# A change to a kernel

A Trainium2 kernel in raw Bass. Each change is traced through the code before it is run; then its result is given, and at the end why.

## The inputs

From the reference program:

~~~python
D_MODEL = 1024
BATCH = 1
SEQ = 1024
DEPTH = 1
DEC_BATCH = 8
DEC_SEQ = 8
PAST_LEN = 1024
PAGE_SIZE = 128
HEAD_DIM = 64
NSA_HEADS = 8
NSA_KV_HEADS = 2
NSA_GROUP = NSA_HEADS // NSA_KV_HEADS
CMP_BLOCK = 32
CMP_STRIDE = 16
CMP_HIDDEN = 2 * HEAD_DIM
SEL_BLOCK = 64
N_SELECT = 16
WINDOW = 512
FOX_HEADS = 8
N_BUCKETS = 32
MAX_DISTANCE = 128
D_FF = 2816
CONV_W = 3
PLE_DIM = 256
Q_BLOCK = 128
ALPHA = (2.0 * DEPTH) ** 0.25
BETA = (8.0 * DEPTH) ** -0.25
LN_EPS = 1e-5
NSA_Q_W = NSA_HEADS * HEAD_DIM
NSA_KV_W = NSA_KV_HEADS * HEAD_DIM
NSA_GATE_W = NSA_HEADS * 3
FOX_W = FOX_HEADS * HEAD_DIM
IN_SPLITS = (NSA_Q_W, 6 * NSA_KV_W, NSA_GATE_W, FOX_W, FOX_W, FOX_W, FOX_HEADS, D_MODEL, D_MODEL)
D_IN = sum(IN_SPLITS)
kernel_name = "hybrid_nsa_fox_decoder_step"
~~~

The reference program's inputs, by name, type and shape:

~~~text
x_prompt: float32 [1, 1024, 1024]
x_sample: float32 [8, 8, 1024]
p_prompt: float32 [1, 1, 1024, 256]
p_sample: float32 [1, 8, 8, 256]
cache_fox_kv: float32 [1, 80, 128, 2, 8, 64]
cache_fox_logf: float32 [1, 80, 128, 8]
cache_nsa_kv: float32 [1, 80, 128, 4, 2, 64]
state_nsa_win: float32 [1, 8, 512, 2, 2, 64]
state_ffn_conv: float32 [1, 8, 2, 2816]
page_table: int32 [8, 8]
w_in: float32 [1, 1024, 4896]
b_forget: float32 [1, 8]
nsa_cmp_pe: float32 [1, 2, 32, 64]
nsa_cmp_w1: float32 [1, 2, 32, 64, 128]
nsa_cmp_w2: float32 [1, 2, 128, 64]
rel_bias: float32 [32, 8]
w_branch_a: float32 [1, 512, 1024]
w_branch_b: float32 [1, 512, 1024]
w_out: float32 [1, 1024, 1024]
ln1_g: float32 [1, 1024]
ln1_b: float32 [1, 1024]
ln2_g: float32 [1, 1024]
ln2_b: float32 [1, 1024]
w_ffn_up: float32 [1, 1024, 2816]
w_ffn_gate: float32 [1, 1024, 2816]
ffn_conv_w: float32 [1, 3, 2816]
ffn_conv_b: float32 [1, 2816]
w_ffn_down: float32 [1, 2816, 1024]
w_ple: float32 [1, 256, 1024]
w_ple_gate: float32 [1, 1024, 1024]
~~~

## The kernel

This version passes the check below. Parts that the changes do not touch are left out, as marked.

~~~python
from contextlib import ExitStack
import concourse.bass as bass
from concourse import mybir
F32 = mybir.dt.float32
I32 = mybir.dt.int32
ALU = mybir.AluOpType
ACT = mybir.ActivationFunctionType
P = 128
D = 1024
KD = D // P
T = 1024
NREQ, TQ = 8, 8
# ... lines 13 to 15 left out
R = T + NREQ * TQ
NT = (R + P - 1) // P
RP = NT * P
NTP = T // P
HD = 64
# ... lines 21 to 23 left out
WINDOW = 512
SEL = 64
DFF = 2816
NFF = DFF // P
PLE = 256
ALPHA = 2.0 ** 0.25
# ... lines 30 to 40 left out
BLOCKS = ((0, 363), (363, 363), (726, R - 726))
# ... lines 42 to 46 left out
class Core:
    def __init__(self, nc, dram, ctx):
        self.nc, self.dram, self.ctx, self.live = nc, dram, ctx, []
        self.ps = ctx.enter_context(nc.psum_tensor("ps", [P, 8, 512], F32))
        self.bank = self.ps[:].rearrange("p b n -> p (b n)")
    def sems(self, *names):
        new = [self.nc.alloc_semaphore(name=n) for n in names]
        self.live += new
        return new
# ... lines 56 to 59 left out
    def scratch(self, name, shape):
        return self.nc.dram_tensor(name, shape, F32, kind="Internal").ap()
def project_rows(k, keep, io):
    nc, ps, bank = k.nc, k.ps, k.bank
    with ExitStack() as local:
        def sb(name, shape):
            return local.enter_context(nc.sbuf_tensor(name, shape, F32))
# ... lines 67 to 81 left out
        block = local.enter_context(nc.Block())
# ... lines 83 to 187 left out
def bias_tile(io, h, masked, first, rows, width):
    row = io["bias_rows"][h if isinstance(h, int) else bass.ds(h, 1)]
    return bass.AP(row.tensor, row.offset + (NDIST if masked else 0) + DIST0 + first, [[2 * NDIST - 1, rows], [1, width]])
def forget_and_bias(k, keep, io):
    nc, ps, bank = k.nc, k.ps, k.bank
    with ExitStack() as local:
        def sb(name, shape):
            return local.enter_context(nc.sbuf_tensor(name, shape, F32))
# ... lines 196 to 209 left out
        block = local.enter_context(nc.Block())
# ... lines 211 to 229 left out
        def _(pool):
            nc.gpsimd.memset(table[32:33, :], NEG).then_inc(table_set, 1)
            nc.gpsimd.memset(ones[:], 1.0).then_inc(table_set, 1)
        @block.tensor
        def _(pe):
            pe.wait_ge(bias_in, 48)
            pe.wait_ge(table_set, 2)
            for n, (s, w_) in enumerate(pieces):
                pe.matmul(ps[0:8, 3 + n, 0:w_], table[:], onehot[:, s:s + w_], start=True, stop=True).then_inc(table_ready, 1)
            pe.wait_ge(logf_done, 1)
            for i in range(NT):
                mm = pe.transpose(ps[0:8, i // 4, (i % 4) * P:(i % 4 + 1) * P], logf[:, i, :], keep.ident[:])
            mm.then_inc(logf_turned, 1)
        @block.scalar
        def _(act):
            for n, (s, w_) in enumerate(pieces):
                act.wait_ge(table_ready, n + 1)
                nc.scalar.copy(rev[:, s:s + w_], ps[0:8, 3 + n, 0:w_]).then_inc(rev_done, 1)
            act.wait_ge(z_done, 3)
            nc.scalar.activation(e[:], neg_abs[:], ACT.Exp).then_inc(act_done, 1)
            act.wait_ge(act_done, 1)
            nc.scalar.activation(ln[:], e[:], ACT.Ln, bias=1.0).then_inc(act_done, 1)
            nc.scalar.activation(keep.gates[:], keep.gates[:], ACT.Sigmoid).then_inc(act_done, 1)
            act.wait_ge(logf_turned, 1)
            nc.scalar.copy(keep.logfT[:], bank[0:8, 0:RP]).then_inc(logfT_done, 1)
# ... lines 255 to 280 left out
def project_queries(k, keep, io):
    nc, ps, bank = k.nc, k.ps, k.bank
# ... lines 283 to 288 left out
        block = local.enter_context(nc.Block())
        @block.sync
        def _(sp):
            with sp.Fori(0, NG) as g:
                sp.wait_ge(nsa_saved, g + 1)
                for kvh in range(NKVH):
                    sp.dma_start(w_nsa[:, :, kvh * HD:(kvh + 1) * HD],
                                 w_in[:, :, bass.ds(C_NQ + kvh * NG * HD + g * HD, HD)]).then_inc(wn_in, 16)
                sp.wait_ge(fox_saved, g + 1)
                sp.dma_start(w_fox[:], w_in[:, :, bass.ds(C_FQ + g * P, P)]).then_inc(wf_in, 16)
        @block.tensor
        def _(pe):
            with pe.Fori(0, NG) as g:
                for base, w, w_there, per, ready, saved in ((0, w_nsa, wn_in, 32, nsa_ready, nsa_saved),
                                                            (QUERY_BLOCKS, w_fox, wf_in, 16, fox_ready, fox_saved)):
                    pe.wait_ge(w_there, per * g + per)
                    pe.wait_ge(saved, g + 1)
                    for b in range(QUERY_BLOCKS):
                        for c in range(KD):
                            mm = pe.matmul(ps[:, base + b, 0:QUERY_N], w[:, c, :], keep.xT[:, c, b * QUERY_N:(b + 1) * QUERY_N],
                                           start=(c == 0), stop=(c == KD - 1))
                    mm.then_inc(ready, 1)
        @block.scalar
        def _(act):
            act.sem_inc(nsa_saved, 1)
            with act.Fori(0, NG) as g:
                act.wait_ge(nsa_ready, g + 1)
                nc.scalar.activation(keep.qT[:, bass.ds(g, 1), :].rearrange("p o (b n) -> p (o b) n", b=QUERY_BLOCKS),
                                     ps[:, 0:QUERY_BLOCKS, 0:QUERY_N],
                                     ACT.Copy, scale=SCALE).then_inc(nsa_saved, 1)
        @block.vector
        def _(dve):
            dve.sem_inc(fox_saved, 1)
            with dve.Fori(0, NG) as g:
                dve.wait_ge(fox_ready, g + 1)
                nc.vector.tensor_scalar(keep.qfT[:, bass.ds(g, 1), :].rearrange("p o (b n) -> p (o b) n", b=QUERY_BLOCKS),
                                        ps[:, QUERY_BLOCKS:2 * QUERY_BLOCKS, 0:QUERY_N], SCALE, None, ALU.mult).then_inc(fox_saved, 1)
# ... lines 326 to 336 left out
        self.bias = sb("cmp_bias" + tag, [P, 2])
# ... lines 338 to 355 left out
        mm = pe.matmul(out[0:CMP_N, HD + h * HD:HD + (h + 1) * HD], cw.hid[:, 1, h, :], cw.w2[:, 1, :], start=True, stop=True)
    return mm
def compress_prompt(k, keep, io):
    nc, ps, bank = k.nc, k.ps, k.bank
    with ExitStack() as local:
        def sb(name, shape):
            return local.enter_context(nc.sbuf_tensor(name, shape, F32))
# ... lines 363 to 368 left out
        block = local.enter_context(nc.Block())
        @block.sync
        def _(sp):
            load_compressor(sp, io, cw, cw_in)
            src = io["o_nsa_kv"][0:T, 0:256].rearrange("(r q two) (c d) -> r two q c d", q=P, two=2, d=HD)
            for r in range(4):
                for par in range(2):
                    sp.dma_start(raw[:, r, :, par, :], src[r, par]).then_inc(raw_in, 16)
# ... lines 377 to 393 left out
        def _(act):
            for c in (0, 2):
                act.wait_ge(raw_turned, c + 1)
                nc.scalar.copy(cw.rawT[:, c, :], ps[:, 0, :]).then_inc(rawT_a, 1)
            act.wait_ge(hid_ready, 1)
            act.wait_ge(pb_saved, 1)
            for kv in range(2):
                nc.scalar.activation(cw.hid[:, kv].rearrange("p h n -> p (h n)"),
                                     ps[:, 3, kv * 2 * CMP_N:(kv + 1) * 2 * CMP_N], ACT.Gelu_apprx_tanh,
                                     bias=cw.bias[:, kv:kv + 1]).then_inc(hid_saved, 1)
        @block.vector
        def _(dve):
            dve.wait_ge(pb_ready, 1)
            nc.vector.tensor_copy(cw.bias[:], ps[:, 2, 0:2]).then_inc(pb_saved, 1)
            for c in (1, 3):
                dve.wait_ge(raw_turned, c + 1)
                nc.vector.tensor_copy(cw.rawT[:, c, :], ps[:, 1, :]).then_inc(rawT_b, 1)
            dve.wait_ge(kcvc_ready, 1)
            nc.vector.tensor_copy(keep.kcT[:, 0:CMP_N], ps[:, 4, 0:CMP_N]).then_inc(kcvc_saved, 1)
            nc.vector.tensor_copy(keep.vc[0:CMP_N, :], ps[0:CMP_N, 4, HD:HD + P]).then_inc(kcvc_saved, 1)
class Unit:
    def __init__(self, n, i, half, branch):
        self.n, self.i, self.half, self.branch = n, i, half, branch
        self.group = 2 * i + half
        if branch == CMP:
            self.k0, self.width = 0, 8 * i + 7
        elif branch == WIN:
            t0 = max(0, i - WINDOW // P)
# ... lines 422 to 424 left out
        self.tiles = [(self.k0 // P + j, s, w) for j, (s, w) in enumerate(split(self.width, P))]
# ... lines 426 to 429 left out
def prompt_attention(k, keep, io):
    nc, ps, bank = k.nc, k.ps, k.bank
    with ExitStack() as local:
        def sb(name, shape):
            return local.enter_context(nc.sbuf_tensor(name, shape, F32))
# ... lines 435 to 458 left out
        block = local.enter_context(nc.Block())
        @block.sync
        def _(sp):
            sp.dma_start(causal[:], io["c_causal"]).then_inc(mask_in, 16)
            sp.wait_ge(io["toeplitz_done"], 16 * 8)
            with sp.Fori(0, NG) as g:
                for half in range(2):
                    sp.dma_start(bias_slc[:, half, :], bias_tile(io, half * NG + g, False, P - T, P, T)).then_inc(bias_in, 16)
                    sp.dma_start(bias_win[:, half, :], bias_tile(io, half * NG + g, True, -WINDOW, P, WINDOW + P)).then_inc(bias_in, 16)
                    row = io["neg_sums"][bass.ds(2 * g + half, 1), :]
                    sp.dma_start(bias_fox[:, half, :], bass.AP(row.tensor, row.offset, [[0, P], [1, T]])).then_inc(bias_in, 16)
                sp.wait_ge(logits_ready, NU * g + NU)
                sp.sem_inc(sp_passed, 1)
# ... lines 472 to 571 left out
        def _(dve):
            def logits(g, u):
                dve.wait_ge(scores_ready, NU * g + u.n + 1)
                dve.sem_inc(dve_passed, 1)
                dst = probs[:, u.n % 3, 0:u.width]
# ... lines 577 to 587 left out
                if u.branch == SLC:
                    bias = bias_slc[:, u.half, T - u.width:T]
                elif u.branch == WIN:
                    bias = bias_win[:, u.half, WINDOW + P - u.width:WINDOW + P]
                else:
                    first = T - P + 31 - u.i * P
                    bias = bias_slc[:, u.half, first:first + 16 * (u.width - 1) + 1:16]
                nc.vector.tensor_tensor_reduce(dst, scores_psum(u), bias, -1.0, FLOOR, ALU.add, ALU.min,
                                               nmax[:, u.n % 4, 0:1]).then_inc(logits_ready, 1)
            def scale(g, n):
# ... lines 598 to 665 left out
def request_attention(k, keep, io):
    nc, ps, bank = k.nc, k.ps, k.bank
    KEYS = PAST + TQ
    with ExitStack() as local:
        def sb(name, shape, dt=F32):
            return local.enter_context(nc.sbuf_tensor(name, shape, dt))
# ... lines 672 to 710 left out
        F, W, C, S = 0, 1, 2, 3
# ... lines 712 to 714 left out
        block = local.enter_context(nc.Block())
# ... lines 716 to 758 left out
        def _(pool):
            for t in (q_nsa, q_fox):
                nc.gpsimd.memset(t[:], 0.0).then_inc(set_ready, 1)
            nc.gpsimd.memset(one[:], 1.0).then_inc(set_ready, 1)
            nc.gpsimd.memset(zero[:], 0.0).then_inc(set_ready, 1)
        @block.tensor
        def _(pe):
# ... lines 766 to 772 left out
            with pe.Fori(0, NREQ) as b:
                state = {"n": 0}
                def saved(n):
                    pe.wait_ge((act_saved, dve_saved)[n % 2], (NTURN // 2) * b + n // 2 + 1)
                def turn(name, items):
                    n = state["n"]
                    assert TURNS[n] == name
                    if n >= 2:
                        saved(n - 2)
                        pe.sem_inc(pe_noted, 1)
                    for rows, cols, src in items:
                        kk = src.shape[0]
                        mm = pe.transpose(ps[0:rows, n % 2, cols[0]:cols[1]], src, keep.ident[0:kk, 0:kk])
                    mm.then_inc(turned, 1)
                    state["n"] += 1
# ... lines 788 to 836 left out
                for c in range(4):
                    for j in range(9):
                        kk = P if j < 8 else TQ
# ... lines 840 to 870 left out
        def _(act):
            act.wait_ge(pb_ready, 1)
            nc.scalar.copy(cw.bias[:], ps[:, 7, 0:2]).then_inc(pb_saved, 1)
            act.wait_ge(pb_saved, 1)
            with act.Fori(0, NREQ) as b:
                def save(name, dst, src, scale=1.0):
                    n = TURNS.index(name)
                    assert n % 2 == 0
                    act.wait_ge(turned, NTURN * b + NTURN + n + 1)
                    nc.scalar.activation(dst, src, ACT.Copy, scale=scale).then_inc(act_saved, 1)
# ... lines 881 to 891 left out
                for kv in range(2):
                    nc.scalar.activation(cw.hid[:, kv].rearrange("p h n -> p (h n)"),
                                         ps[:, 5, kv * 2 * CMP_N:(kv + 1) * 2 * CMP_N], ACT.Gelu_apprx_tanh,
                                         bias=cw.bias[:, kv:kv + 1]).then_inc(hid_saved, 1)
# ... lines 896 to 907 left out
        def _(dve):
            dve.sem_inc(out_saved, 2)
# ... lines 910 to 912 left out
            with dve.Fori(0, NREQ) as b:
                state = {"n": 0}
                def step(ins):
                    state["n"] += 1
                    ins.then_inc(dve_step, 1)
                    dve.wait_ge(dve_step, STEPS * b + state["n"])
                def save(name, dst, src):
                    n = TURNS.index(name)
                    assert n % 2 == 1
                    dve.wait_ge(turned, NTURN * b + NTURN + n + 1)
                    nc.vector.tensor_copy(dst, src).then_inc(dve_saved, 1)
                def logits(j, dst, scores, bias):
                    dve.wait_ge(scores_ready, 4 * b + j + 1)
                    dve.sem_inc(dve_noted, 1)
# ... lines 927 to 943 left out
                dve.wait_ge(turned, NTURN * b + NTURN + n1 + 1)
                nc.vector.tensor_scalar(neg_c[:, 512:1024], ps[0:8, 1, :], -1.0, None, ALU.mult).then_inc(dve_saved, 1)
                dve.wait_ge(dve_saved, (NTURN // 2) * b + 1)
                dve.wait_ge(act_saved, (NTURN // 2) * b + 1)
                nc.vector.tensor_tensor_scan(neg_c[:], one[:].broadcast_to([8, KEYS]), neg_c[:], 0.0, ALU.mult, ALU.add).then_inc(neg_c_ready, 1)
# ... lines 949 to 955 left out
                nc.vector.tensor_copy(vc[0:CMP_N, :], ps[0:CMP_N, 6, HD:HD + P]).then_inc(kcvc_saved, 1)
# ... lines 957 to 962 left out
                nc.vector.tensor_scalar(p_fox[:], p_fox[:], coef[:, F:F + 1], None, ALU.mult).then_inc(scaled, 1)
                save("p_fox_new", pT_fox[0:TQ, 8, :], ps[0:TQ, 1, 0:64])
                over_sum(C)
                nc.vector.tensor_scalar(p_cmp_n[:, 0:CMP_N], p_cmp[:, 0:CMP_N], coef[:, C:C + 1], None, ALU.mult).then_inc(scaled, 1)
                dve.wait_ge(scaled, 5 * b + 2)
                nc.vector.tensor_scalar(p_cmp_g[:, 0:CMP_N], p_cmp_n[:, 0:CMP_N],
                                        gates[:, bass.ds(b, 1), CMP:CMP + 1].rearrange("p o j -> p (o j)"), None, ALU.mult).then_inc(scaled, 1)
                over_sum(W, WIN)
                nc.vector.tensor_scalar(p_win[:], p_win[:], coef[:, W:W + 1], None, ALU.mult).then_inc(scaled, 1)
                dve.wait_ge(out_ready, 2 * b + 3)
                dve.sem_inc(dve_noted, 1)
                for h in range(2):
                    rows = slice(h * HD, (h + 1) * HD)
                    ins = nc.vector.tensor_copy(keep.qfT[rows, :, tok],
                                                ps[rows, 5, 0:64].rearrange("p (c x) -> p c x", c=4)[:, :, h * 8:h * 8 + 8])
                ins.then_inc(out_saved, 1)
# ... lines 979 to 986 left out
                dve.wait_ge(turned, NTURN * b + NTURN + TURNS.index("p_fox_new") + 1)
# ... lines 988 to 995 left out
                nc.vector.tensor_scalar(p_slc[:], p_slc[:], coef[:, S:S + 1], None, ALU.mult).then_inc(scaled, 1)
                save("p_slc_new", pT_slc[0:TQ, 8, :], ps[0:TQ, 1, 0:64])
                dve.wait_ge(out_ready, 2 * b + 4)
                dve.sem_inc(dve_noted, 1)
                for h in range(2):
                    rows = slice(h * HD, (h + 1) * HD)
                    ins = nc.vector.tensor_copy(keep.qT[rows, :, tok],
                                                ps[rows, 6, h * 32:(h + 1) * 32].rearrange("p (g t) -> p g t", t=TQ))
                ins.then_inc(out_saved, 1)
                assert state["n"] == STEPS
def merge_branches(k, keep, io):
    nc, ps, bank = k.nc, k.ps, k.bank
    with ExitStack() as local:
        def sb(name, shape):
            return local.enter_context(nc.sbuf_tensor(name, shape, F32))
# ... lines 1011 to 1014 left out
        w_there = k.sems("merge_w0_in", "merge_w1_in")
        products, sig_done, half_done, merged = k.sems("merge_products", "merge_sig", "merge_half", "merged_done")
        w_in = io["w_in"][0].rearrange("(k p) f -> p k f", p=P)
        w_a = io["w_branch_a"][0].rearrange("(h g d) f -> h d g f", h=NKVH, d=HD)
        w_b = io["w_branch_b"][0].rearrange("(c p) f -> p c f", p=P)
        block = local.enter_context(nc.Block())
        @block.sync
        def _(sp):
            with sp.Fori(0, KD // 2) as c2:
                for e in range(2):
                    cols = bass.ds((2 * c2 + e) * P, P)
                    sp.wait_ge(merged, 6 * c2 + 3 * e + 3)
                    sp.dma_start(w_gate[e][:, 0], w_in[:, :, bass.ds(C_GA + (2 * c2 + e) * P, P)]).then_inc(w_there[e], 16)
                    sp.dma_start(w_gate[e][:, 1], w_in[:, :, bass.ds(C_GB + (2 * c2 + e) * P, P)]).then_inc(w_there[e], 16)
                    for h in range(NKVH):
                        sp.dma_start(w_branch[e][h * HD:(h + 1) * HD, 0], w_a[h][:, :, cols]).then_inc(w_there[e], 16)
                    sp.dma_start(w_branch[e][:, 1], w_b[:, :, cols]).then_inc(w_there[e], 16)
        @block.tensor
        def _(pe):
            with pe.Fori(0, KD // 2) as c2:
                for e in range(2):
                    pe.wait_ge(w_there[e], 80 * c2 + 80)
                    for b, (t0, n) in enumerate(BLOCKS):
                        j = 3 * e + b
                        pe.wait_ge(merged, 6 * c2 + j + 5)
                        for side, o in ((0, keep.qT), (1, keep.qfT)):
                            for c in range(KD):
                                pe.matmul(ps[:, 4 * (j % 2) + side, 0:n], w_gate[e][:, side, c, :], keep.xT[:, c, t0:t0 + n],
                                          start=(c == 0), stop=(c == KD - 1))
                            for c in range(4):
                                mm = pe.matmul(ps[:, 4 * (j % 2) + 2 + side, 0:n], w_branch[e][:, side, c, :], o[:, c, t0:t0 + n],
# ... lines 1046 to 1048 left out
        def _(act):
            with act.Fori(0, KD // 2) as c2:
                for j in range(6):
                    n = BLOCKS[j % 3][1]
                    act.wait_ge(products, 6 * c2 + j + 1)
                    nc.scalar.activation(sig[:, j % 2, :, 0:n], ps[:, 4 * (j % 2):4 * (j % 2) + 2, 0:n],
                                         ACT.Sigmoid).then_inc(sig_done, 1)
        @block.vector
        def _(dve):
            dve.sem_inc(merged, 6)
            with dve.Fori(0, KD // 2) as c2:
                for j in range(6):
                    t0, n = BLOCKS[j % 3]
                    q = 4 * (j % 2)
                    dve.wait_ge(sig_done, 6 * c2 + j + 1)
                    dve.wait_ge(merged, 6 * c2 + j + 6)
                    nc.vector.tensor_tensor(part[:, :, 0:n], sig[:, j % 2, :, 0:n], ps[:, q + 2:q + 4, 0:n],
                                            ALU.mult).then_inc(half_done, 1)
# ... lines 1067 to 1178 stand in the diff
    TAIL = 2 + 2 * NREQ
    with ExitStack() as local:
        def sb(name, shape):
            return local.enter_context(nc.sbuf_tensor(name, shape, F32))
        w_ug = [sb(f"w_ug{e}", [P, 2, KD, P]) for e in range(2)]
        up = [sb(f"up{e}", [P, 2 + T]) for e in range(2)]
        up_r = [sb(f"up_r{e}", [P, NREQ, 2 + TQ]) for e in range(2)]
        conv = sb("conv", [P, 3, 512])
        taps = sb("taps", [P, 4, NFF])
        cur = [sb(f"cur_taps{e}", [P, 4]) for e in range(2)]
        prev = sb("prev", [2 * NREQ, DFF])
        prevT = sb("prevT", [P, NFF, 2 * NREQ])
        tail = [sb(f"tail{e}", [P, TAIL]) for e in range(2)]
        tail_rows = sb("tail_rows", [TAIL, DFF])
        w_there = k.sems("ug_w0_in", "ug_w1_in")
        (taps_in, prev_in, prev_turned, prevT_saved, zeroed, chunk_set, products, up_saved, conv_step, conv_ready,
         gelu_done, h_done, tail_set, tail_turned, tail_saved, tail_out,
         pool_noted) = k.sems(
# ... lines 1197 to 1201 left out
        block = local.enter_context(nc.Block())
        @block.sync
        def _(sp):
            sp.dma_start(prev[:], io["state_ffn_conv"][0].rearrange("b k f -> (b k) f")).then_inc(prev_in, 16)
            for n in range(3):
                sp.dma_start(taps[:, n, :], io["ffn_conv_w"][0, n].rearrange("(c p) -> p c", p=P), allow_slow_non_contiguous=True).then_inc(taps_in, 16)
            sp.dma_start(taps[:, 3, :], io["ffn_conv_b"][0].rearrange("(c p) -> p c", p=P), allow_slow_non_contiguous=True).then_inc(taps_in, 16)
            with sp.Fori(0, NFF // 2) as c2:
                for e in range(2):
                    cols = bass.ds((2 * c2 + e) * P, P)
                    sp.wait_ge(h_done, 6 * c2 + 3 * e + 3)
                    sp.dma_start(w_ug[e][:, 0], w_up[:, :, cols]).then_inc(w_there[e], 16)
                    sp.dma_start(w_ug[e][:, 1], w_gate[:, :, cols]).then_inc(w_there[e], 16)
            sp.wait_ge(tail_saved, NFF + 1)
# ... lines 1216 to 1219 left out
        def _(pool):
            for e in range(2):
                nc.gpsimd.memset(up[e][:, 0:2], 0.0).then_inc(zeroed, 1)
            pool.sem_inc(tail_set, 4)
            pool.wait_ge(prevT_saved, 1)
            pool.wait_ge(taps_in, 64)
            with pool.Fori(0, NFF // 2) as c2:
# ... lines 1227 to 1231 left out
                for e in range(2):
                    pool.wait_ge(up_saved, 6 * c2 + 3 * e + 3)
                    pool.wait_ge(tail_turned, 2 * c2 + e + 1)
                    pool.sem_inc(pool_noted, 1)
# ... lines 1236 to 1238 left out
        def _(pe):
            pe.sem_inc(tail_turned, 2)
# ... lines 1241 to 1244 left out
            with pe.Fori(0, NFF // 2) as c2:
                for e in range(2):
                    pe.wait_ge(w_there[e], 32 * c2 + 32)
# ... lines 1248 to 1255 left out
                for e in range(2):
                    pe.wait_ge(tail_set, 4 * c2 + 2 * e + 6)
                    pe.wait_ge(tail_saved, 2 * c2 + e + 1)
                    pe.transpose(ps[0:TAIL, 7, 0:P], tail[e][:], keep.ident[:]).then_inc(tail_turned, 1)
        @block.scalar
        def _(act):
            act.wait_ge(prev_turned, 1)
            nc.scalar.copy(prevT[:].rearrange("p c r -> p (c r)"), ps[:, 6, 0:16 * NFF]).then_inc(prevT_saved, 1)
            act.sem_inc(tail_saved, 1)
            act.wait_ge(zeroed, 2)
            with act.Fori(0, NFF // 2) as c2:
                def save(j):
# ... lines 1268 to 1272 left out
                    if b < 2:
                        nc.scalar.copy(up[j // 3][:, 2 + t0:2 + t0 + n], src[:, 0:n]).then_inc(up_saved, 1)
                    else:
                        nc.scalar.copy(up[j // 3][:, 2 + t0:2 + T], src[:, 0:T - t0])
                        nc.scalar.copy(up_r[j // 3][:, :, 2:2 + TQ], src[:, T - t0:n].rearrange("p (b t) -> p b t", t=TQ)).then_inc(up_saved, 1)
# ... lines 1278 to 1288 left out
        def _(dve):
            dve.sem_inc(h_done, 6)
            with dve.Fori(0, NFF // 2) as c2:
                for j in range(6):
# ... lines 1293 to 1302 left out
                    for rows, c in parts:
                        ins = nc.vector.tensor_scalar(c, rows[0], cur[e][:, 0:1], cur[e][:, 3:4], ALU.mult, ALU.add)
                    ins.then_inc(conv_step, 1)
                    dve.wait_ge(conv_step, base + 1)
                    for rows, c in parts:
                        ins = nc.vector.scalar_tensor_tensor(out=c, in0=rows[1], scalar=cur[e][:, 1:2], in1=c, op0=ALU.mult, op1=ALU.add)
                    ins.then_inc(conv_step, 1)
                    dve.wait_ge(conv_step, base + 2)
                    for rows, c in parts:
                        ins = nc.vector.scalar_tensor_tensor(out=c, in0=rows[2], scalar=cur[e][:, 2:3], in1=c, op0=ALU.mult, op1=ALU.add)
                    ins.then_inc(conv_ready, 1)
                    dve.wait_ge(gelu_done, 6 * c2 + j + 1)
                    nc.vector.tensor_tensor(keep.hT[:, bass.ds(2 * c2 + e, 1), t0:t0 + n].rearrange("p o n -> p (o n)"),
                                            conv[:, j % 3, 0:n], ps[:, 2 * (j % 3) + 1, 0:n], ALU.mult).then_inc(h_done, 1)
def layer_output(k, keep, io):
    nc, ps, bank = k.nc, k.ps, k.bank
    x = keep.xT
    KP = PLE // P
    with ExitStack() as local:
        def sb(name, shape):
            return local.enter_context(nc.sbuf_tensor(name, shape, F32))
# ... lines 1324 to 1330 left out
        w_there = k.sems("ple_w0_in", "ple_w1_in")
        (p_in, p_turned, p_saved, products, sig_done, half_done, y_done, y_turned, rows_saved, rows_free, stored0, stored1) = k.sems(
            "p_in", "p_turned", "p_saved", "ple_products", "ple_sig", "ple_half", "y_done", "y_turned", "y_saved", "rows_free",
            "stored0", "stored1")
        stored = (stored0, stored1)
        wg = io["w_ple_gate"][0].rearrange("(k p) f -> p k f", p=P)
        wp = io["w_ple"][0].rearrange("(k p) f -> p k f", p=P)
        block = local.enter_context(nc.Block())
        @block.sync
        def _(sp):
            sp.dma_start(p_rows[:], io["p_all"].rearrange("(i p) f -> p i f", p=P)).then_inc(p_in, 16)
            with sp.Fori(0, KD // 2) as c2:
                for e in range(2):
                    cols = bass.ds((2 * c2 + e) * P, P)
                    sp.wait_ge(y_done, 6 * c2 + 3 * e + 3)
                    sp.dma_start(w_g[e][:], wg[:, :, cols]).then_inc(w_there[e], 16)
                    sp.dma_start(w_p[e][:], wp[:, :, cols]).then_inc(w_there[e], 16)
        @block.gpsimd
        def _(pool):
            pool.sem_inc(rows_free, 2)
            with pool.Fori(0, KD // 2) as c2:
                for e in range(2):
                    cols = bass.ds((2 * c2 + e) * P, P)
                    pool.wait_ge(rows_saved, 4 * c2 + 2 * e + 4)
                    pool.dma_start(io["o_y"][0:T, cols].rearrange("(i p) f -> p i f", p=P), rows[e][:, 0:NTP, :]).then_inc(stored[e], 16)
                    pool.dma_start(io["o_y"][T:R, cols], rows[e][0:R - T, NTP, :]).then_inc(stored[e], 16)
                for e in range(2):
                    pool.wait_ge(stored[e], 32 * c2 + 32)
                    pool.sem_inc(rows_free, 1)
        @block.tensor
        def _(pe):
            pe.sem_inc(y_turned, 2)
# ... lines 1363 to 1370 left out
            with pe.Fori(0, KD // 2) as c2:
                for e in range(2):
                    pe.wait_ge(w_there[e], 32 * c2 + 32)
                    for b, (t0, n) in enumerate(BLOCKS):
                        j = 3 * e + b
                        pe.wait_ge(y_done, 6 * c2 + j + 5)
                        for c in range(KD):
                            pe.matmul(ps[:, 2 * (j % 2), 0:n], w_g[e][:, c, :], x[:, c, t0:t0 + n], start=(c == 0), stop=(c == KD - 1))
                        for c in range(KP):
                            mm = pe.matmul(ps[:, 2 * (j % 2) + 1, 0:n], w_p[e][:, c, :], pT[:, c, t0:t0 + n], start=(c == 0), stop=(c == KP - 1))
# ... lines 1381 to 1383 left out
                    for i in range(NT):
                        n = min(P, R - i * P)
                        mm = pe.transpose(ps[0:n, 4 + i // 4, (i % 4) * P:(i % 4 + 1) * P], y[e][:, i * P:i * P + n], keep.ident[:])
                    mm.then_inc(y_turned, 1)
        @block.scalar
        def _(act):
            for c in range(KP):
                act.wait_ge(p_turned, c + 1)
                nc.scalar.copy(pT[:, c, :], bank[:, 4 * 512:4 * 512 + RP]).then_inc(p_saved, 1)
            act.sem_inc(rows_saved, 2)
            with act.Fori(0, KD // 2) as c2:
                for e in range(2):
                    for b in range(3):
                        j, n = 3 * e + b, BLOCKS[b][1]
# ... lines 1398 to 1402 left out
                    nc.scalar.copy(rows[e][0:R - T, NTP, :], ps[0:R - T, 6, 0:P]).then_inc(rows_saved, 1)
        @block.vector
        def _(dve):
            dve.sem_inc(y_done, 6)
            with dve.Fori(0, KD // 2) as c2:
                for j in range(6):
                    e, (t0, n) = j // 3, BLOCKS[j % 3]
                    dve.wait_ge(sig_done, 6 * c2 + j + 1)
                    nc.vector.tensor_tensor(sig[:, j % 2, 0:n], sig[:, j % 2, 0:n], ps[:, 2 * (j % 2) + 1, 0:n], ALU.mult).then_inc(half_done, 1)
                    dve.wait_ge(half_done, 6 * c2 + j + 1)
                    if j % 3 == 0:
                        dve.wait_ge(y_turned, 2 * c2 + e + 1)
                    nc.vector.tensor_tensor(y[e][:, t0:t0 + n], sig[:, j % 2, 0:n],
                                            x[:, bass.ds(2 * c2 + e, 1), t0:t0 + n].rearrange("p o n -> p (o n)"), ALU.add).then_inc(y_done, 1)
class Keep:
    pass
def hybrid_nsa_fox_step(nc, io):
    with ExitStack() as ctx:
        k = Core(nc, io, ctx)
        keep = Keep()
# ... lines 1423 to 1428 stand in the diff
        keep.ident = sb(ctx, "ident", [P, P])
        keep.logfT = sb(ctx, "logfT", [8, RP])
        keep.gates = sb(ctx, "gates", [P, NT, 24])
        keep.xT = sb(ctx, "xT", [P, KD, RP])
        mixers = ctx.enter_context(ExitStack())
        keep.qT = sb(mixers, "qT", [P, NG, R])
        keep.qfT = sb(mixers, "qfT", [P, 4, R])
        with ExitStack() as early:
            keep.fkT = sb(early, "fkT", [P, 4, RP])
            keep.keyT = sb(early, "keyT", [P, 2, RP])
            keep.v_slc = sb(early, "v_slc", [P, NT, P])
            keep.v_win = sb(early, "v_win", [P, NT, P])
            keep.fv = sb(early, "fv", [P, NT, FW])
            keep.ff = sb(early, "ff", [P, NT, 8])
            project_rows(k, keep, io)
            forget_and_bias(k, keep, io)
            project_queries(k, keep, io)
            keep.kcT = sb(early, "kcT", [P, 64])
            keep.vc = sb(early, "vc", [64, P])
            compress_prompt(k, keep, io)
            prompt_attention(k, keep, io)
        request_attention(k, keep, io)
# ... lines 1451 to 1464 stand in the diff
    def bucket(dist):
        n = np.maximum(dist, 0)
        nf = np.maximum(n, 1).astype(np.float32)
        large = 16 + (np.log(nf / np.float32(16)) / np.float32(np.log(8.0)) * np.float32(16)).astype(np.int32)
        return np.where(n < 16, n, np.minimum(large, 31))
    dist = DIST0 - np.arange(NDIST)
    onehot = np.zeros((33, 2, NDIST), np.float32)
    for w in range(2):
        masked = (dist < 0) | ((dist >= WINDOW) if w else False)
        row = np.where(masked, 32, bucket(dist))
        onehot[row, w, np.arange(NDIST)] = 1.0
    ident = np.eye(P, dtype=np.float32)
    q = np.arange(P)
    causal = np.where(q[None, :] > q[:, None], np.float32(NEG), np.float32(0)).astype(np.float32)
    row = np.arange(64)
    newmask = np.where(np.arange(TQ)[None, :] > (row % 8)[:, None], np.float32(NEG), np.float32(0)).astype(np.float32)
# ... lines 1481 to 1483 left out
    same = ((row[:, None] // 32 == row[None, :] // 32) & (row[:, None] % 8 == row[None, :] % 8)).astype(np.float32)
    spread = (np.arange(8)[:, None] == row[None, :] // 8).astype(np.float32)
    block = np.broadcast_to(np.arange(16, dtype=np.float32), (64, 16)).copy()
    return dict(c_onehot=onehot.reshape(33, 2 * NDIST), c_ident=ident, c_causal=causal, c_newmask=newmask,
                c_overlap=overlap, c_same=same, c_spread=spread, c_block=block)
_OUTS = [("y", (R, D)), ("fox_kv", (RP, 2 * FW)), ("logf", (RP, 8)), ("nsa_kv", (RP, 512)),
         ("win_rows", (RP, 256)), ("win_sample", (NREQ, WINDOW, 256)),
         ("conv_prompt", (2, DFF)), ("conv_sample", (2 * NREQ, DFF))]
def kernel(**inputs):
# ... lines 1493 to 1496 left out
    def rows(a, b, n):
        a, b = a.reshape(T, -1), b.reshape(NREQ * TQ, -1)
        return np.concatenate([a, b, np.zeros((n - R, a.shape[1]), a.dtype)])
    given["x_all"] = rows(given.pop("x_prompt"), given.pop("x_sample"), RP + P)
# ... lines 1501 to 1512 left out
    return (
        o["y"][:T].reshape(1, T, D), o["y"][T:].reshape(NREQ, TQ, D),
        o["fox_kv"][:T].reshape(1, 1, T, 2, 8, HD), o["fox_kv"][T:R].reshape(1, NREQ, TQ, 2, 8, HD),
        o["logf"][:T].reshape(1, 1, T, 8), o["logf"][T:R].reshape(1, NREQ, TQ, 8),
# ... lines 1517 to 1521 left out
~~~

## The check

Each version is built for the chip and then run in the instruction-level simulator with its race detector on. The run must end, and the outputs must be finite and agree with the reference within bounds. A version can fail by a data race, a semaphore race, a deadlock, NaN or inf, wrong values, a read of memory that it has not written, or a refusal by the build. The simulator fills memory that was never written with NaN and refuses most reads of bytes that still belong to an earlier tile. The race detector takes semaphore waits and drains, with what follows from them, as order. Queue order serves between TensorE's matmuls and transposes, except in the row-tile case below; on another engine it does not order a compute instruction's write after an earlier compute instruction's read, whatever the distance. It also counts as data races, when nothing orders them, two engines on one PSUM bank and 32-partition quadrant, reads included; two matmuls from different row tiles of one tiling mode into one bank and quadrant; and two Pool instructions in which different Q7 cores both read or both write the same 16 partitions, the cores being counted from each operand's start partition. A wait on an engine's compute instruction covers its earlier compute instructions. Most reads of SBUF or PSUM bytes last written under another tensor's name are refused, padding included.

## Change 1, to the kernel above

~~~diff
--- before.py
+++ after.py
@@ -1067,112 +1067,171 @@
                     dve.wait_ge(half_done, 6 * c2 + j + 1)
                     nc.vector.tensor_tensor(keep.mergedT[:, bass.ds(2 * c2 + j // 3, 1), t0:t0 + n].rearrange("p o n -> p (o n)"),
                                             part[:, 0, 0:n], part[:, 1, 0:n], ALU.add).then_inc(merged, 1)
-def add_product(k, io, tag, weights, kk, src, res):
+def row_tile(i):
+    return i * P, min(P, R - i * P)
+def product_rows(k, keep, io, tag, weights, kk, src, residual, kept, gain, shift, group):
     nc, ps, bank = k.nc, k.ps, k.bank
-    with ExitStack() as local:
-        w = [local.enter_context(nc.sbuf_tensor(f"w_{tag}{e}", [P, kk, P], F32)) for e in range(2)]
-        w_there = k.sems(f"{tag}_w0_in", f"{tag}_w1_in")
-        product, added = k.sems(f"{tag}_product", f"{tag}_added")
-        w_dram = weights.rearrange("(k p) f -> p k f", p=P)
-        block = local.enter_context(nc.Block())
-        @block.sync
-        def _(sp):
-            with sp.Fori(0, KD // 2) as c2:
-                for e in range(2):
-                    sp.wait_ge(added, 6 * c2 + 3 * e + 3)
-                    sp.dma_start(w[e][:], w_dram[:, :, bass.ds((2 * c2 + e) * P, P)]).then_inc(w_there[e], 16)
-        @block.tensor
-        def _(pe):
-            with pe.Fori(0, KD // 2) as c2:
-                for e in range(2):
-                    pe.wait_ge(w_there[e], 16 * c2 + 16)
-                    for b, (t0, n) in enumerate(BLOCKS):
-                        pe.wait_ge(added, 6 * c2 + 3 * e + b + 1)
-                        for c in range(kk):
-                            mm = pe.matmul(ps[:, 3 * e + b, 0:n], w[e][:, c, :], src[:, c, t0:t0 + n],
-                                           start=(c == 0), stop=(c == kk - 1))
-                        mm.then_inc(product, 1)
-        @block.vector
-        def _(dve):
-            dve.sem_inc(added, 6)
-            with dve.Fori(0, KD // 2) as c2:
-                for j in range(6):
-                    t0, n = BLOCKS[j % 3]
-                    r = res[:, bass.ds(2 * c2 + j // 3, 1), t0:t0 + n].rearrange("p o n -> p (o n)")
-                    dve.wait_ge(product, 6 * c2 + j + 1)
-                    nc.vector.scalar_tensor_tensor(out=r, in0=r, scalar=ALPHA, in1=ps[:, j, 0:n],
-                                                   op0=ALU.mult, op1=ALU.add).then_inc(added, 1)
-def normalise(k, io, tag, gain, shift, r):
-    nc, ps, bank = k.nc, k.ps, k.bank
+    passes = [list(range(s, min(s + group, NT))) for s in range(0, NT, group)]
+    ring = kk if group == 1 else 6
+    loads = [(n, c) for n in range(1 if group == 1 else len(passes)) for c in range(kk)]
+    SLOTS = 4
     with ExitStack() as local:
         def sb(name, shape):
             return local.enter_context(nc.sbuf_tensor(f"{tag}_{name}", shape, F32))
-        mean_of, eps = sb("mean_of", [P, P]), sb("eps", [P, 1])
-        g, s = sb("g", [P, KD]), sb("s", [P, KD])
-        squares, rstd = sb("squares", [P, KD, 512]), sb("rstd", [P, 3, 512])
-        set_up, gs_in, mean_ready, centred, squared, var_ready, std_done, rstd_done, scaled, done = k.sems(*(
-            f"{tag}_{x}" for x in ("set_up", "gs_in", "mean_ready", "centred", "squared", "var_ready", "std_done",
-                                   "rstd_done", "scaled", "done")))
-        PARTS = 4
+        w = sb("w", [P, ring, D])
+        x = sb("slots", [P, SLOTS, D])
+        full = sb("full", [P, 2, D])
+        gain_row, shift_row = sb("gain_row", [P, D]), sb("shift_row", [P, D])
+        g, s = sb("gain", [P, KD]), sb("shift", [P, KD])
+        eps = sb("eps", [P, 1])
+        stats, moments, rstd = sb("stats", [P, 2, 2, 6]), sb("moments", [P, 2, 2]), sb("rstd", [P, 2])
+        w_there = k.sems(*(f"{tag}_w{j}_in" for j in range(ring)))
+        x_there = k.sems(*(f"{tag}_x{j}_in" for j in range(SLOTS)))
+        (gs_in, set_up, w_used, product, evacuated, stat_done, aggregated, std_done, rstd_done, normed, turned, saved,
+         scaled, full_done) = k.sems(*(
+            f"{tag}_r_{n}" for n in ("gs_in", "set_up", "w_used", "product", "evacuated", "stat_done", "aggregated",
+                                   "std_done", "rstd_done", "normed", "turned", "saved", "scaled", "full_done")))
+        stored = k.sems(f"{tag}_stored0", f"{tag}_stored1")
         block = local.enter_context(nc.Block())
+        def halves(i):
+            return [(2 * (i % 3) + n, n * 512) for n in range(2)]
         @block.sync
         def _(sp):
-            for dst, src in ((g, gain), (s, shift)):
-                sp.dma_start(dst[:], src.rearrange("(k p) -> p k", p=P), allow_slow_non_contiguous=True).then_inc(gs_in, 16)
+            for n, (_, c) in enumerate(loads):
+                if n >= ring:
+                    sp.wait_ge(w_used, n - ring + 1)
+                sp.dma_start(w[:, n % ring, :], weights[c * P:(c + 1) * P, :]).then_inc(w_there[n % ring], 16)
+        @block.tensor
+        def _(pe):
+            def partial(i, c, slot):
+                t0, m = row_tile(i)
+                ins = None
+                for b, col in halves(i):
+                    if c == 0 and i >= 3:
+                        pe.wait_ge(evacuated, 2 * (i - 3) + col // 512 + 1)
+                    if m == P:
+                        ins = pe.matmul(ps[:, b, :], src[:, c, t0:t0 + P], w[:, slot, col:col + 512],
+                                        start=(c == 0), stop=(c == kk - 1))
+                    else:
+                        q = (c % 2) * HD
+                        ins = pe.matmul(ps[q:q + m, b, :], src[:, c, t0:t0 + m], w[:, slot, col:col + 512],
+                                        start=(c < 2), stop=(c >= kk - 2))
+                    if c == kk - 1:
+                        ins.then_inc(product, 1)
+                return ins
+            def turn(i):
+                t0, m = row_tile(i)
+                pe.wait_ge(normed, i + 1)
+                for h in range(2):
+                    if i:
+                        pe.wait_ge(saved, 2 * (i - 1) + h + 1)
+                    for j in range(4):
+                        c = 4 * h + j
+                        ins = pe.transpose(ps[:, 6 + h, j * P:j * P + m], x[0:m, i % SLOTS, c * P:(c + 1) * P], keep.ident[0:m, 0:m])
+                    ins.then_inc(turned, 1)
+            for n, tiles in enumerate(passes):
+                for c in range(kk):
+                    load = n * kk + c if group > 1 else c
+                    if group > 1 or n == 0:
+                        pe.wait_ge(w_there[load % ring], 16 * (load // ring + 1))
+                    for i in tiles:
+                        ins = partial(i, c, load % ring)
+                    if group > 1 and n * kk + c + ring < len(loads):
+                        pe.sem_inc(w_used, 1)
+                    late = (6, 8, 10) if group > 1 else (kk - 1,)
+                    if n and c in late and late.index(c) < len(passes[n - 1]):
+                        turn(passes[n - 1][late.index(c)])
+            for i in passes[-1]:
+                turn(i)
+        @block.vector
+        def _(dve):
+            dve.wait_ge(set_up, 1)
+            def evacuate(i):
+                t0, m = row_tile(i)
+                dve.wait_ge(x_there[i % SLOTS], 16 * (i // SLOTS + 1))
+                for b, col in halves(i):
+                    r = x[0:m, i % SLOTS, col:col + 512]
+                    dve.wait_ge(product, 2 * i + col // 512 + 1)
+                    ins = nc.vector.scalar_tensor_tensor(out=r, in0=r, scalar=ALPHA, in1=ps[0:m, b, :], op0=ALU.mult, op1=ALU.add)
+                    if m == P:
+                        ins.then_inc(evacuated, 1)
+                    else:
+                        ins.then_inc(scaled, 1)
+                        dve.wait_ge(scaled, col // 512 + 1)
+                        nc.vector.tensor_tensor(r, r, ps[HD:HD + m, b, :], ALU.add).then_inc(evacuated, 1)
+            def moments_of(i):
+                t0, m = row_tile(i)
+                dve.wait_ge(evacuated, 2 * i + 2)
+                for h in range(2):
+                    nc.vector.bn_stats(stats[0:m, i % 2, h, :], x[0:m, i % SLOTS, h * 512:(h + 1) * 512]).then_inc(stat_done, 1)
+                dve.wait_ge(stat_done, 2 * i + 2)
+                nc.vector.bn_aggr(moments[0:m, i % 2, :], stats[0:m, i % 2].rearrange("p a b -> p (a b)")).then_inc(aggregated, 1)
+            def norm(i):
+                t0, m = row_tile(i)
+                dve.wait_ge(std_done, i + 1)
+                nc.vector.reciprocal(rstd[0:m, i % 2:i % 2 + 1], rstd[0:m, i % 2:i % 2 + 1]).then_inc(rstd_done, 1)
+                dve.wait_ge(rstd_done, i + 1)
+                r = x[0:m, i % SLOTS, :]
+                nc.vector.tensor_scalar(r, r, moments[0:m, i % 2, 0:1], rstd[0:m, i % 2:i % 2 + 1], ALU.subtract, ALU.mult).then_inc(normed, 1)
+            for tiles in passes:
+                for i in tiles:
+                    evacuate(i)
+                for i in tiles:
+                    moments_of(i)
+                    norm(i)
+        @block.scalar
+        def _(act):
+            act.wait_ge(set_up, 1)
+            act.wait_ge(gs_in, 16 * 4)
+            def deviation(i):
+                t0, m = row_tile(i)
+                act.wait_ge(aggregated, i + 1)
+                nc.scalar.activation(rstd[0:m, i % 2:i % 2 + 1], moments[0:m, i % 2, 1:2], ACT.Sqrt, bias=eps[0:m, :]).then_inc(std_done, 1)
+            def save(i):
+                t0, m = row_tile(i)
+                for h in range(2):
+                    act.wait_ge(turned, 2 * i + h + 1)
+                    for j in range(4):
+                        c = 4 * h + j
+                        ins = nc.scalar.activation(keep.xT[:, c, t0:t0 + m], ps[:, 6 + h, j * P:j * P + m], ACT.Identity,
+                                                   bias=s[:, c:c + 1], scale=g[:, c:c + 1])
+                    ins.then_inc(saved, 1)
+            for n, tiles in enumerate(passes):
+                for i in tiles:
+                    deviation(i)
+                for i in tiles:
+                    save(i)
         @block.gpsimd
         def _(pool):
-            nc.gpsimd.memset(mean_of[:], 1.0 / D).then_inc(set_up, 1)
+            def load(i):
+                t0, m = row_tile(i)
+                pool.dma_start(x[0:m, i % SLOTS, :], residual[t0:t0 + m, :]).then_inc(x_there[i % SLOTS], 16)
             nc.gpsimd.memset(eps[:], EPS).then_inc(set_up, 1)
-        @block.tensor
-        def _(pe):
-            pe.wait_ge(set_up, 2)
-            for b, (t0, n) in enumerate(BLOCKS):
-                for c in range(KD):
-                    mm = pe.matmul(ps[:, b, 0:n], mean_of[:], r[:, c, t0:t0 + n], start=(c == 0), stop=(c == KD - 1))
-                mm.then_inc(mean_ready, 1)
-            for b, (t0, n) in enumerate(BLOCKS):
-                for c in range(KD):
-                    if c % 2 == 0:
-                        pe.wait_ge(squared, PARTS * b + c // 2 + 1)
-                    mm = pe.matmul(ps[:, 3 + b, 0:n], mean_of[:], squares[:, c, 0:n], start=(c == 0), stop=(c == KD - 1))
-                mm.then_inc(var_ready, 1)
-        @block.scalar
-        def _(act):
-            def square(b, q):
-                t0, n = BLOCKS[b]
-                act.wait_ge(centred, PARTS * b + q + 1)
-                if b:
-                    act.wait_ge(var_ready, b)
-                nc.scalar.activation(squares[:, 2 * q:2 * q + 2, 0:n], r[:, 2 * q:2 * q + 2, t0:t0 + n],
-                                     ACT.Square).then_inc(squared, 1)
-            for b in range(3):
-                for q in range(PARTS):
-                    square(b, q)
-            act.wait_ge(gs_in, 32)
-            for b, (t0, n) in enumerate(BLOCKS):
-                act.wait_ge(var_ready, b + 1)
-                nc.scalar.activation(rstd[:, b, 0:n], ps[:, 3 + b, 0:n], ACT.Sqrt, bias=eps[:]).then_inc(std_done, 1)
-            for b, (t0, n) in enumerate(BLOCKS):
-                for c in range(KD):
-                    if c % 2 == 0:
-                        act.wait_ge(scaled, PARTS * b + c // 2 + 1)
-                    nc.scalar.activation(r[:, c, t0:t0 + n], r[:, c, t0:t0 + n], ACT.Identity, bias=s[:, c:c + 1],
-                                         scale=g[:, c:c + 1]).then_inc(done, 1)
-        @block.vector
-        def _(dve):
-            for b, (t0, n) in enumerate(BLOCKS):
-                dve.wait_ge(mean_ready, b + 1)
-                for q in range(PARTS):
-                    x = r[:, 2 * q:2 * q + 2, t0:t0 + n]
-                    nc.vector.tensor_tensor(x, x, ps[:, b:b + 1, 0:n].broadcast_to([P, 2, n]), ALU.subtract).then_inc(centred, 1)
-            for b, (t0, n) in enumerate(BLOCKS):
-                dve.wait_ge(std_done, b + 1)
-                nc.vector.reciprocal(rstd[:, b, 0:n], rstd[:, b, 0:n]).then_inc(rstd_done, 1)
-                dve.wait_ge(rstd_done, b + 1)
-                dve.wait_ge(squared, PARTS * (b + 1))
-                for q in range(PARTS):
-                    x = r[:, 2 * q:2 * q + 2, t0:t0 + n]
-                    nc.vector.tensor_tensor(x, x, rstd[:, b:b + 1, 0:n].broadcast_to([P, 2, n]), ALU.mult).then_inc(scaled, 1)
+            for i in range(SLOTS):
+                load(i)
+            for dst, row in ((gain_row, gain), (shift_row, shift)):
+                pool.dma_start(dst[:], bass.AP(row.tensor, row.offset, [[0, P], [1, D]])).then_inc(gs_in, 16)
+            for dst, row in ((g, gain), (s, shift)):
+                pool.dma_start(dst[:], row.rearrange("(k p) -> p k", p=P), allow_slow_non_contiguous=True).then_inc(gs_in, 16)
+            pool.wait_ge(gs_in, 16 * 4)
+            for i in range(NT):
+                t0, m = row_tile(i)
+                if kept is not None:
+                    f = full[0:m, i % 2, :]
+                    pool.wait_ge(normed, i + 1)
+                    if i >= 2:
+                        pool.wait_ge(stored[i % 2], 16 * (i // 2))
+                    nc.gpsimd.tensor_tensor(f, x[0:m, i % SLOTS, :], gain_row[0:m, :], ALU.mult).then_inc(full_done, 1)
+                    pool.wait_ge(full_done, 2 * i + 1)
+                    nc.gpsimd.tensor_tensor(f, f, shift_row[0:m, :], ALU.add).then_inc(full_done, 1)
+                    pool.wait_ge(full_done, 2 * i + 2)
+                    pool.dma_start(kept[t0:t0 + m, :], f).then_inc(stored[i % 2], 16)
+                if i + SLOTS < NT:
+                    pool.wait_ge(turned, 2 * i + 2)
+                    load(i + SLOTS)
+            if kept is not None:
+                pool.wait_ge(stored[0], 16 * ((NT + 1) // 2))
+                pool.wait_ge(stored[1], 16 * (NT // 2))
 def gated_ffn(k, keep, io):
     nc, ps, bank = k.nc, k.ps, k.bank
     x = keep.xT
@@ -1423,6 +1482,7 @@
         io["rev"] = k.scratch("rev_dram", (8, 2 * NDIST))
         io["bias_rows"] = k.scratch("bias_rows", (8, P, 2 * NDIST))
         io["neg_sums"] = k.scratch("neg_sums", (8, T))
+        io["x1_rows"] = k.scratch("x1_rows", (R, D))
         io["gate_rows"] = k.scratch("gate_rows", (NREQ * TQ, 24))
         def sb(stack, name, shape):
             return stack.enter_context(nc.sbuf_tensor(name, shape, F32))
@@ -1451,14 +1511,14 @@
         k.recycle()
         keep.mergedT = sb(mixers, "mergedT", [P, KD, R])
         merge_branches(k, keep, io)
-        add_product(k, io, "out", io["w_out"][0], KD, keep.mergedT, keep.xT)
+        product_rows(k, keep, io, "out", io["w_out"][0], KD, keep.mergedT, io["x_all"], io["x1_rows"],
+                     io["ln1_g"][0], io["ln1_b"][0], 1)
         mixers.close()
-        normalise(k, io, "ln1", io["ln1_g"][0], io["ln1_b"][0], keep.xT)
         with ExitStack() as ffn:
             keep.hT = sb(ffn, "hT", [P, NFF, R])
             gated_ffn(k, keep, io)
-            add_product(k, io, "down", io["w_ffn_down"][0], NFF, keep.hT, keep.xT)
-        normalise(k, io, "ln2", io["ln2_g"][0], io["ln2_b"][0], keep.xT)
+            product_rows(k, keep, io, "down", io["w_ffn_down"][0], NFF, keep.hT, io["x1_rows"], None,
+                         io["ln2_g"][0], io["ln2_b"][0], 3)
         layer_output(k, keep, io)
 def shape_constants():
     import numpy as np
~~~

### Trace

1. Hunks in order.
   - Hunk 1 removes `add_product` and `normalise`, with their semaphores. It adds `row_tile` and `product_rows`, which use token-major tiles, PSUM banks 0-5 for products and 6-7 for transposes. The buffers are `w` (ring), `x` (4 slots), `full`, gain and shift tiles, `eps`, `stats`, `moments`, `rstd`, plus about 28 semaphores per call.
   - Hunk 2 adds the DRAM scratch `x1_rows` (R, D).
   - Hunk 3 calls `product_rows` as "out" (kk=8, group=1, kept `x1_rows`) and as "down" (kk=22, group=3, kept None). The `normalise` calls go.

2. Shapes. R = 1024+64 = 1088 and NT = 9, so tile 8 has m = 64. For group 1 there are nine passes, ring 8 and 8 loads. For group 3 the passes are [0,1,2], [3,4,5], [6,7,8], with ring 6 and 66 loads.

3. Space. In "out" the visible kept tensors are ident 512, logfT 4608, gates 864, xT 36864, qT and qfT 34816, mergedT 34816: 112480 bytes. The new ones are 32768+16384+8192+8192 plus about 190, total near 178000. In "down", 42848 + hT 95744 + about 57530 is near 196100, against about 208 KiB. Both fit on the printed tensors.

4. Product banks. `halves(i)` gives 2*(i%3)+n, so tile 3 reuses tile 0's banks. PE waits `evacuated` for 2*(i-3)+n+1: tile 3 half 0 waits for 1, half 1 for 2, tile 8 half 1 for 12. DVE increments twice per tile in that order. `product` rises at c = kk-1, twice per tile in tile order, and DVE waits 2*i+n+1. These agree.

5. Does the half-height tile 8 accumulate properly? Even c writes partitions 0-63 and odd c 64-127, with `start=(c < 2)`. The PSUM page of the Trainium skill says the clear covers only the quadrants written, so the two groups in one bank do not disturb each other. They are column tiles with K=128, not row tiles. DVE adds ps[0:64], waits `scaled`, then adds ps[64:128]. Only one SBUF input takes part, so the two-SBUF-input quadrant rule does not arise. The product increment sits on the odd last c, which follows the even one on PE.

6. Statistics with two slots in a group of three. Tile 2 reuses slot 0. `bn_stats(2)` overwrites stats that `bn_aggr(0)` read; `norm(0)` waited `std_done` 1, which follows `aggregated` 1. `bn_aggr(2)` overwrites moments read by `norm(0)`; its wait on `stat_done` 6 covers earlier DVE instructions. ACT's write of rstd slot 0 for tile 2 waits `aggregated` 3, which is after `norm(0)`. The in-place `norm` follows a `stat_done` wait covering the reads of x. Each slot is safe.

7. Slots of x. `load(i+4)` follows `turned` 2*i+2, so both transposes of tile i are complete, and they follow `normed`. With kept, Pool's own read was waited through `full_done`. Each `x_there` semaphore has one DMA in flight. `full` is refilled after `stored[i%2]` reaches 16*(i//2): 16 at i=2, 64 at i=8. The final waits are 80 and 64, matching five even and four odd stores, so `x1_rows` is complete before "down" loads it.

8. Deadlock? Group 1: turn(i) stands after pass i+1's last product; pass 3 needs evacuated(0) only, and load(4) needs turn(0) in pass 1. Group 3: evacuating tile 4 needs turn(0) at pass 1 c=6; tile 8 needs turn(4) at pass 2 c=8. ACT runs the three deviations before its saves, which wait only for turns already ahead of it. No cycle.

9. Transposes use banks 6+h after `saved` 2*(i-1)+h+1; ACT increments after the fourth chunk of each half. Gain and shift are per feature in `g[:, c]` and `s[:, c]`; `gs_in` 64 covers all four loads. `eps` is set before use through `set_up`.

10. The weight ring in "out": 8 loads into 8 slots, never overwritten. Nothing to order there.

11. The weight ring in "down". SP runs
   `sp.wait_ge(w_used, n - ring + 1)`
   and then overwrites `w[:, n % ring, :]`. For n=6 it waits for 1 and writes slot 0; for n=65 it waits for 60 and writes slot 5. The matching signal is
   `ins = partial(i, c, load % ring)` followed by `pe.sem_inc(w_used, 1)`.
   The count is right: 60 increments, given only while load + 6 < 66. But is it a completion? `ins`, the last matmul, receives no `w_used` increment; the increment is a separate semaphore operation behind it.

12. The PSUM page states that semaphore operations run on the sequencer, which waits only for earlier engine instructions to be dispatched, so a trailing increment may fire while a matmul is still in flight. The tensor engine page gives a 64-deep queue. At c=0, six matmuls (three tiles, two halves) read slot 0; the sequencer can pass them and raise `w_used` to 1 while they are queued.

13. Does another edge order the DMA after those reads? SP has no other wait in the block. `product` first rises at c=21 and is read by DVE, not SP. The waits on `w_there` order PE after the DMA, not the reverse. The printed kernel elsewhere uses `sem_inc` after waits (`pe_noted`, `sp_passed`, `rows_free`) or as an initial credit; none of the printed ones stands for completion of an engine instruction. So the write of w slot 0 by load 6 and the matmul reads of load 0 are unordered.

14. One reservation: how the builder lowers `sem_inc` on PE is not printed. If it drained the engine, the ring would be ordered. By the stated sequencer rule it does not.

15. Weighing. The numerics, slots, counts and operands close. The remaining fault is the weight ring of the "down" call: SP's DMA of load 6 into `w` slot 0 against the c=0 matmuls of pass 0, behind an increment that does not signal completion. The forecast is a data race on `w`, met in the first pass of "down".

Verdict before the run: it fails with a data race (chance of passing: 23 in 100).

### Result

The version failed with a data race.

~~~text
RaceCondition: Single-core race (core 0)
WRITE(down_w) without proper synchronization with prior op READ(down_w) which is PE instruction #6625, but this WRITE is only synchronized with PE instructions through #6620. The current op is SDMA packets on HWDGE queue of SP (qSPDynamicHW) engines 0,1,2,3,4,5,6,7,8,9,10,11,12,13,14,15 (#674 on engine 0).
Prior Instruction I-6608 :  PE Matmult out=[dt.float32@ps_set+2048:[[4096, 128], [1, 512]]] in=[dt.float32@down_w_set:[[6144, 128], [1, 512]], dt.float32@hT_set+256:[[23936, 128], [1, 128]]] start_tensor_calc=True stop_tensor_calc=False tile_size=(128, 128) tile_position=(0, 0) 
Current Instruction I-6482 :  SP DMACopy wait:S[down_r_w_used]>=1 out=[dt.float32@down_w_set:[[6144, 128], [1, 1024]]] in=[dt.float32@in_w_ffn_down_set+786432:[[1024, 128], [1, 1024]]] queue=qSPDynamicHW mode=Copy oob_is_err=True cce_op=AluOpType.bypass single_packet=False ant_dge_precooked=True  update:S[down_w0_in]+=16
~~~

## Trying a fix

Steps 11 to 13 found it: the SP DMA I-6482 waits `down_r_w_used` >= 1, yet that bare increment covers PE only through #6620. Read #6625, printed as I-6608, is tile 2's first-half matmul at c=0, still reading slot 0. The increment must follow matmul completion.

~~~diff
--- before.py
+++ after.py
@@ -1138,5 +1138,9 @@
                         ins = partial(i, c, load % ring)
                     if group > 1 and n * kk + c + ring < len(loads):
-                        pe.sem_inc(w_used, 1)
+                        if c < kk - 1:
+                            ins.then_inc(w_used, 1)
+                        else:
+                            pe.wait_ge(product, 2 * tiles[-1] + 2)
+                            pe.sem_inc(w_used, 1)
                     late = (6, 8, 10) if group > 1 else (kk - 1,)
                     if n and c in late and late.index(c) < len(passes[n - 1]):
~~~

The group's last matmul now signals, covering earlier reads. At c=21 it already carries `product`, so PE waits for 6 or 12 before its bare increment, avoiding a second increment on one instruction. The 60 signals remain in order, and PE's own products need nothing later, so no deadlock arises. No space is added. The main risk is a fault hidden later in "down" or in `layer_output`; the slot and statistics orders traced make that modest. Chance of passing: 84 in 100.

The patched version passed the check.

The run confirms that the patched version passes the check; it was not run on a chip. The patch cures the fault: 58 increments now sit on matmuls, and two follow a wait on `product`. PE now stops at the end of passes 0 and 1 until its matmuls complete. The six-slot ring stays. No run tested either branch alone.

## Why change 1 failed

The deciding rule is on the PSUM page of the Trainium skill: a sequencer-only increment waits for dispatch, not completion, so an increment that is to signal completion belongs on the engine instruction itself or on a drain. Before the change, SP's refill waited on `added`, which rides on the DVE instruction that follows a wait on `product`, so the matmul reads were complete. By that page a chip could load new weights under queued matmuls (not run).

The trace in hindsight. Steps 11 to 13 decided it, and they hold: the count of 60 closes, but the increment was not attached to a matmul, and SP had no other edge. Step 14's doubt, how `sem_inc` on PE is lowered, is settled for the checker: the bare increment did not order the DMA behind the read. The patched version keeps a bare `w_used` increment only behind a wait on `product`. Step 3 took NG as 4 from a left-out line; the printed use `half * NG + g` over eight heads supports it.

To carry over. When a ring buffer is refilled by DMA on a count from the engine that reads it, check that each increment sits on the last reading instruction or a later compute instruction of that engine, sits on a drain behind it, or follows a wait that covers its completion. A separate `sem_inc` behind TensorE matmuls can fire while they are still in flight.
